# A change to a kernel

A Trainium2 kernel in Tile for eight cores. Each change is traced through the code before it is run; then its result is given, and at the end why.

## The inputs

From the reference program:

~~~python
D_MODEL = 1024
BATCH = 1
SEQ = 1024
DEPTH = 1
HEAD_DIM = 64
NSA_HEADS = 8
NSA_KV_GROUPS = 2
NSA_HPG = NSA_HEADS // NSA_KV_GROUPS
NSA_WIDTH = NSA_HEADS * HEAD_DIM
CMP_BLOCK = 32
CMP_STRIDE = 16
SLC_BLOCK = 64
SLC_TOPK = 16
WIN = 512
FORCE_SCORE = 1.0e4
DIL_HEADS = 8
DIL_WIDTH = DIL_HEADS * HEAD_DIM
DIL_PATTERNS = ((128, 1), (512, 4), (2048, 16))
Q_BLOCK = 128
RMS_EPS = 1e-6
N_ALIBI_HEADS = NSA_HEADS + DIL_HEADS
C_NSA_Q = NSA_WIDTH
C_NSA_KV = 6 * NSA_KV_GROUPS * HEAD_DIM
C_NSA_GATE = 3 * NSA_HEADS
C_NSA_Z = NSA_WIDTH
C_DIL_QKV = 3 * DIL_WIDTH
C_DIL_Z = DIL_WIDTH
C_MERGE = 2 * D_MODEL
C_IN = C_NSA_Q + C_NSA_KV + C_NSA_GATE + C_NSA_Z + C_DIL_QKV + C_DIL_Z + C_MERGE
kernel_name = 'nsa_dilated_hybrid_block'
_drawn_inputs = setup_float32
def setup_float32(seed: int = 0) -> dict:
    key = jax.random.key(0)
    ks = jax.random.split(key, 13)
    hd = HEAD_DIM
    def nrm(k, shape, scale):
        return jax.random.normal(k, shape, jnp.float32) * scale
    return {
        'x': nrm(ks[0], (BATCH, SEQ, D_MODEL), 1.0),
        'norm_g': 1.0 + nrm(ks[1], (DEPTH, D_MODEL), 0.05),
        'w_in': nrm(ks[2], (DEPTH, D_MODEL, C_IN), D_MODEL ** -0.5),
        'cmp_pos_k': nrm(ks[3], (DEPTH, CMP_BLOCK, hd), 0.1),
        'cmp_w1_k': nrm(ks[4], (DEPTH, CMP_BLOCK, hd, hd), (CMP_BLOCK * hd) ** -0.5),
        'cmp_w2_k': nrm(ks[5], (DEPTH, hd, hd), hd ** -0.5),
        'cmp_pos_v': nrm(ks[6], (DEPTH, CMP_BLOCK, hd), 0.1),
        'cmp_w1_v': nrm(ks[7], (DEPTH, CMP_BLOCK, hd, hd), (CMP_BLOCK * hd) ** -0.5),
        'cmp_w2_v': nrm(ks[8], (DEPTH, hd, hd), hd ** -0.5),
        'w_br_nsa': nrm(ks[9], (DEPTH, NSA_WIDTH, D_MODEL), NSA_WIDTH ** -0.5),
        'w_br_dil': nrm(ks[10], (DEPTH, DIL_WIDTH, D_MODEL), DIL_WIDTH ** -0.5),
        'w_out': nrm(ks[11], (DEPTH, D_MODEL, D_MODEL), D_MODEL ** -0.5),
        'final_g': 1.0 + nrm(ks[12], (D_MODEL,), 0.05),
    }
def setup_float32(seed=0):
    import zlib
    import numpy as np
    out = dict(_drawn_inputs(seed))
    spreads = {}
    factors = {'norm_g': 3.587, 'cmp_pos_k': 8.0, 'cmp_w1_k': 3.6, 'cmp_w2_k': 3.553, 'cmp_pos_v': 5.347}
    for name, (base, spread) in spreads.items():
        noise = np.random.default_rng([zlib.crc32(name.encode()), seed]).standard_normal(out[name].shape)
        drawn = base * np.exp(spread * noise) if base else spread * noise
        out[name] = __import__('jax').numpy.asarray(drawn.astype(out[name].dtype))
    for name, factor in factors.items():
        out[name] = (out[name] * factor).astype(out[name].dtype)
    return out
def setup_inputs():
    return {k: jnp.asarray(v).astype(jnp.bfloat16) for k, v in setup_float32(0).items()}
~~~

## The kernel

This version passes the check below.

~~~python
import ml_dtypes
import numpy as np
import concourse.bass as bass
import concourse.tile as tile
from concourse import mybir
BF = mybir.dt.bfloat16
H16 = mybir.dt.float16
F32 = mybir.dt.float32
ACT = mybir.ActivationFunctionType
ALU = mybir.AluOpType
AX = mybir.AxisListType
NEG = -1.0e30
GROUPS = [list(range(8))]
C_KV = 512
C_G = 1280
C_ZN = 1304
C_QD = 1816
C_KD = 2328
C_VD = 2840
C_ZD = 3352
C_MG = 3864
def input_shard_spec():
    return {"x": (None, ("core_a", "core_b", "hbm"), None)}
def _bf(a):
    return np.ascontiguousarray(np.asarray(a, np.float32).astype(ml_dtypes.bfloat16))
def _split3(v):
    v = np.asarray(v, np.float64)
    hi = v.astype(np.float16).astype(np.float64)
    mid = (v - hi).astype(np.float16).astype(np.float64)
    lo = (v - hi - mid).astype(np.float16).astype(np.float64)
    return hi, mid, lo
def _tables():
    s = 2.0 ** (-8.0 * np.arange(1, 17) / 16)
    s = s.astype(np.float32).astype(np.float64)
    pos = np.arange(1024)
    qtab = np.zeros((8, 2, 32, 1024))
    for c in range(8):
        for b in range(2):
            sl = s[2 * c + b]
            parts = _split3(sl)
            vp = _split3(-sl * pos)
            for i in range(3):
                qtab[c, b, i] = parts[i]
                qtab[c, b, 3 + i] = parts[i]
                qtab[c, b, 6 + i] = vp[i]
    def krows(kpos, sel):
        t = np.zeros((35, len(kpos)))
        t[0:3] = (kpos // 128) * 128
        t[3:6] = kpos % 128
        t[6:9] = 1.0
        t[32 + sel] = -64.0
        return t
    ktab = np.stack([krows(pos, 0), krows(pos, 1)])
    ctab = krows(np.arange(64) * 16 + 31, 2)
    q = np.arange(128)[:, None]
    u = np.arange(1024)[None, :]
    def mult(d):
        return (
            ((d >= 0) & (d <= 128)).astype(float)
            + ((d >= 0) & (d <= 512) & (d % 4 == 0))
            + ((d >= 0) & (d % 16 == 0))
        )
    a_dil = np.where(mult(q - (u - 896)) > 0, 0.0, NEG)
    m_dil = mult(u - q)
    masks = np.concatenate([a_dil, m_dil], axis=1)
    h = np.float16
    pair = (np.arange(128)[:, None] % 64 == np.arange(128)[None, :] % 64).astype(np.float32)
    return qtab.astype(h), ktab.astype(h), ctab.astype(h), _bf(masks), np.eye(128).astype(h), pair
DENSE = [[0], [1], [7, 2], [3, 6], [5, 4]]
WINDOW = [[1, 6], [7, 0], [3], [5, 4], [2]]
PE = mybir.EngineType.PE
SP = mybir.EngineType.SP
DVE = mybir.EngineType.DVE
ACTE = mybir.EngineType.Activation
def _layout(b):
    at, banks = {}, []
    for bi, kbs in enumerate(WINDOW if b == 1 else DENSE):
        off = 0
        for kb in kbs:
            r0 = kb - kb % 2
            r1 = min(8, kb + 5) if b == 1 else 8
            r1 += r1 % 2
            at[kb] = (bi, off, r0, r1)
            off += 64 * (r1 - r0)
        lo = 64 if kbs[0] % 2 else 0
        hi = off - (64 if b == 1 and kbs[-1] % 2 == 0 and kbs[-1] + 4 < 8 else 0)
        banks.append((kbs, lo, hi, off))
    return at, banks
def kernel(tc: tile.TileContext, ins: dict, outs: list) -> None:
    nc = tc.nc
    tabs = _tables()
    names = ("qtab_c", "ktab_c", "ctab_c", "masks_c", "eye_c", "pair_c")
    drams = [nc.inline_tensor(t, name=n) for t, n in zip(tabs, names)]
    with (
        tc.sbuf_pool(name="sb", bufs=1) as sb,
        tc.sbuf_pool(name="wk", bufs=2) as wk,
        tc.psum_pool(name="pb", bufs=2) as pb,
        tc.psum_pool(name="pp", bufs=2) as pp,
        tc.psum_pool(name="ps", bufs=2) as ps,
    ):
        _body(tc, nc, ins, outs, drams, sb, wk, pb, pp, ps)
def _body(tc, nc, ins, outs, drams, sb, wk, pb, pp, ps):
    region = tc.manual_schedule(engines={SP, PE})
    region.__enter__()
    x, w_in, out = ins["x"], ins["w_in"], outs[0]
    qtab, ktab, ctab, masks, eye, pair = drams
    wv = w_in[0].rearrange("(kt p) c -> p kt c", p=128)
    xo = sb.tile([128, 1024], BF, name="xo")
    nc.sync.dma_start(out=xo[:], in_=x[0])
    g8 = sb.tile([8, 128], BF, name="g8")
    nc.scalar.dma_start(out=g8[:], in_=ins["norm_g"][0].rearrange("(a b) -> a b", a=8))
    wkv = sb.tile([128, 8, 768], BF, name="wkv", tag="wkv")
    wh = sb.tile([128, 8, 192], BF, name="wh")
    nc.sync.dma_start(out=wkv[:, 0:4, :], in_=wv[:, 0:4, C_KV : C_KV + 768])
    pid = nc.sync.partition_id()
    def hcol(base):
        return bass.ds(base + pid * 64, 64)
    for i, base in enumerate([0, C_QD, C_KD]):
        nc.sync.dma_start(out=wh[:, :, i * 64 : (i + 1) * 64], in_=wv[:, :, hcol(base)])
    nc.sync.dma_start(out=wkv[:, 4:8, :], in_=wv[:, 4:8, C_KV : C_KV + 768])
    mhalf = sb.tile([128, 1], F32, name="mhalf")
    nc.vector.memset(mhalf[:], -0.5)
    ident_t = sb.tile([128, 128], H16, name="ident")
    ident = ident_t[:]
    nc.gpsimd.memset(ident, 1.0)
    nc.gpsimd.affine_select(
        ident, ident, pattern=[[-1, 128]], compare_op=ALU.is_equal, fill=0.0, base=0, channel_multiplier=1
    )
    zb = sb.tile([128, 1024], BF, name="zb")
    nc.vector.memset(zb[:], 0.0)
    junk = sb.tile([128, 1024], BF, name="junk")
    ssq = sb.tile([128, 2], F32, name="ssq")
    nc.scalar.activation(junk[:, 0:512], xo[:, 0:512], ACT.Square, scale=1.0 / 32, accum_out=ssq[:, 0:1])
    nc.vector.tensor_tensor_reduce(
        junk[:, 512:1024], xo[:, 512:1024], xo[:, 512:1024], 1.0 / 1024, 0.0, ALU.mult, ALU.add, ssq[:, 1:2]
    )
    ms = sb.tile([128, 1], F32, name="ms")
    nc.vector.tensor_scalar(ms[:], ssq[:, 0:1], ssq[:, 1:2], 1e-6, ALU.add, ALU.add)
    rstd = sb.tile([128, 1], F32, name="rstd")
    rstd_i = nc.gpsimd.tensor_tensor(rstd[:], ms[:], mhalf[:], ALU.pow)
    diag = sb.tile([128, 128], H16, name="diag")
    nc.vector.tensor_scalar(diag[:], ident, rstd[:], None, ALU.mult)
    gp = ps.tile([128, 512], F32, name="gp", tag="s")
    nc.tensor.matmul(gp[:, 0:8], lhsT=g8[:], rhs=ident[0:8, 0:8], start=True, stop=True)
    gT = sb.tile([128, 8], F32, name="gT")
    nc.vector.tensor_copy(gT[:], gp[:, 0:8])
    xT = sb.tile([128, 8, 128], H16, name="xT")
    for h in range(2):
        tp = pp.tile([128, 4, 128], F32, name="tp", tag="p")
        for i in range(4):
            kt = 4 * h + i
            nc.tensor.matmul(
                tp[:, i, :], lhsT=xo[:, kt * 128 : (kt + 1) * 128], rhs=diag[:], start=True, stop=True
            )
        nc.vector.tensor_tensor(
            xT[:, 4 * h : 4 * h + 2, :],
            tp[:, 0:2, :],
            gT[:, 4 * h : 4 * h + 2].unsqueeze(2).to_broadcast([128, 2, 128]),
            ALU.mult,
        )
        for i in (2, 3):
            nc.scalar.mul(xT[:, 4 * h + i, :], tp[:, i, :], gT[:, 4 * h + i : 4 * h + i + 1])
    wr = sb.tile([128, 8, 67], BF, name="wr")
    wz = sb.tile([128, 8, 128], BF, name="wz")
    qn = sb.tile([128, 1024], H16, name="qn")
    qd = sb.tile([128, 1024], H16, name="qd")
    kd = sb.tile([128, 1024], H16, name="kd")
    kc = sb.tile([128, 64], H16, name="kc")
    ks = sb.tile([128, 1024], H16, name="ks")
    kw = sb.tile([128, 1024], H16, name="kw")
    nc.vector.tensor_copy(qd[64:65, 0:1], xT[64:65, 5, 0:1])
    nc.sync.dma_start(out=qd[64:96, :], in_=qtab[bass.ds(pid, 1), 1].rearrange("a r c -> (a r) c"))
    nc.sync.dma_start(out=kd[64:99, :], in_=ktab[0])
    mk = sb.tile([128, 2048], BF, name="mk")
    nc.sync.dma_start(out=mk[:], in_=masks[:, :])
    a_dil = mk[:, 0:1024]
    m_dil = mk[:, 1024:2048]
    nc.sync.dma_start(out=wr[:, :, 0:64], in_=wv[:, :, hcol(C_VD)])
    for i, col in enumerate([hcol(C_ZN), hcol(C_ZD)]):
        nc.sync.dma_start(out=wz[:, :, i * 64 : (i + 1) * 64], in_=wv[:, :, col])
    wg = wv[:, :, C_G : C_G + 24].rearrange("p kt (b h) -> p kt b h", b=3)
    for b in range(3):
        nc.sync.dma_start(out=wr[:, :, 64 + b : 65 + b], in_=wg[:, :, b, bass.ds(pid, 1)])
    w1 = sb.tile([128, 32, 64], BF, name="w1")
    w2 = sb.tile([128, 64], BF, name="w2")
    pos = sb.tile([32, 128], BF, name="pos")
    nc.sync.dma_start(out=kc[64:99, :], in_=ctab[:, :])
    for i, n in enumerate(("k", "v")):
        p = slice(i * 64, (i + 1) * 64)
        nc.sync.dma_start(out=w1[p, :, :], in_=ins["cmp_w1_" + n][0].rearrange("l d e -> d l e"))
        nc.sync.dma_start(out=w2[p, :], in_=ins["cmp_w2_" + n][0])
        nc.sync.dma_start(out=pos[:, p], in_=ins["cmp_pos_" + n][0])
    nc.sync.dma_start(out=qn[64:96, :], in_=qtab[bass.ds(pid, 1), 0].rearrange("a r c -> (a r) c"))
    nc.sync.dma_start(out=ks[64:99, :], in_=ktab[0])
    nc.sync.dma_start(out=kw[64:99, :], in_=ktab[1])
    wmg = sb.tile([128, 8, 2048], BF, name="wmg")
    for n in (2, 3, 0, 1):
        nc.sync.dma_start(
            out=wmg[:, :, n * 512 : (n + 1) * 512], in_=wv[:, :, C_MG + n * 512 : C_MG + (n + 1) * 512]
        )
    wo = sb.tile([128, 8, 1024], BF, name="wo")
    nc.sync.dma_start(out=wo[:], in_=ins["w_out"][0].rearrange("(kt p) c -> p kt c", p=128))
    xr = sb.tile([128, 2, 512], BF, name="xr")
    fg = sb.tile([128, 512], BF, name="fg")
    for j in range(2):
        p = slice(64 * j, 64 * j + 64)
        c = slice(512 * j, 512 * j + 512)
        nc.sync.dma_start(out=xr[p], in_=x[0, :, c].rearrange("(h i) f -> i h f", h=2))
        nc.sync.dma_start(out=fg[p, :], in_=ins["final_g"][c].partition_broadcast(64))
    pairm = sb.tile([128, 128], F32, name="pairm")
    nc.sync.dma_start(out=pairm[:], in_=pair[:, :])
    a_slc_t = sb.tile([128, 1024], BF, name="a_slc")
    a_win_t = sb.tile([128, 640], BF, name="a_win")
    a_cmp_t = sb.tile([128, 512], BF, name="a_cmp")
    t_diag_t = sb.tile([128, 128], BF, name="t_diag")
    t_far_t = sb.tile([128, 128], BF, name="t_far")
    t_cmp_t = sb.tile([128, 1024], BF, name="t_cmp")
    t_dil_t = sb.tile([128, 1024], BF, name="t_dil")
    a_slc, a_win, a_cmp = a_slc_t[:], a_win_t[:], a_cmp_t[:]
    t_diag, t_far, t_cmp, t_dil = t_diag_t[:], t_far_t[:], t_cmp_t[:], t_dil_t[:]
    def tri(o, i, pattern, op, base, cm):
        nc.gpsimd.affine_select(o, i, pattern=pattern, compare_op=op, fill=NEG, base=base, channel_multiplier=cm)
    def build_masks():
        nc.gpsimd.memset(a_slc[:, 0:896], 0.0)
        nc.gpsimd.memset(a_win[:, 128:512], 0.0)
        tri(a_slc[:, 896:1024], zb[:, 0:128], [[-1, 128]], ALU.is_ge, 0, 1)
        tri(a_win[:, 512:640], zb[:, 0:128], [[-1, 128]], ALU.is_ge, 0, 1)
        tri(a_win[:, 0:128], zb[:, 0:128], [[1, 128]], ALU.is_gt, 0, -1)
        tri(t_diag, zb[:, 0:128], [[1, 128]], ALU.is_ge, 0, -1)
        tri(t_far, zb[:, 0:128], [[-1, 128]], ALU.is_gt, 0, 1)
        for i in range(8):
            tri(a_cmp[:, i * 64 : (i + 1) * 64], zb[:, 0:64], [[-16, 64]], ALU.is_ge, 128 * i - 31, 1)
        tri(t_cmp, zb[:], [[1, 1024]], ALU.is_ge, -31, -16)
        nc.gpsimd.tensor_scalar(t_dil, m_dil, 0.0, NEG, ALU.is_equal, ALU.mult)
    xa = [sb.tile([128, 8, 512], H16, name="xa%d" % i, tag="xa%d" % i) for i in range(2)]
    cT = sb.tile([128, 1056], H16, name="cT")
    vkv = sb.tile([128, 8, 128], H16, name="vkv")
    snd = sb.tile([128, 4, 8, 128], H16, name="snd", tag="snd")
    dump = ps.tile([128, 512], F32, name="dump", tag="s")
    def warm(n):
        for _ in range(n):
            nc.tensor.matmul(dump[:], lhsT=ident, rhs=xo[:, 0:512], start=True, stop=True)
    landed = [xa[0][:], xa[1][:], ks[0:64, :], kw[0:64, :], cT[:, 16:1040], vkv[:]]
    with tc.collective(replica_groups=GROUPS, shared_outs=landed, sems=6) as cc:
        sems = cc.sems
        for h in range(2):
            cc.remote_dma_broadcast_einops(
                xa[h][:],
                xT[:, 4 * h : 4 * h + 4, :].rearrange("p a b -> p (a b)"),
                remote_sem=sems[h],
                repeat="R p f -> S p R f",
            )
        pt4 = [pb.tile([128, 2, 512], F32, name="pt4%d" % i, tag="b") for i in range(2)]
        pv2 = pp.tile([128, 2, 2, 64], F32, name="pv2", tag="p")
        warm(2)
        wvv = wkv[:, :, 384:768].rearrange("p kt (j c) -> p kt j c", j=3)
        for kh in range(2):
            kts = range(4 * kh, 4 * kh + 4)
            for t, j in enumerate((2, 4, 0, 1)):
                for kt in kts:
                    nc.tensor.matmul(
                        pt4[t // 2][:, t % 2, 0:128],
                        lhsT=wkv[:, kt, j * 128 : (j + 1) * 128],
                        rhs=xT[:, kt, :],
                        start=kt == 0,
                        stop=kt == 7,
                        skip_group_check=True,
                    )
            for kt in kts:
                nc.tensor.matmul(
                    pv2[:].rearrange("p b g d -> p b (g d)"),
                    lhsT=xT[:, kt, :],
                    rhs=wvv[:, kt, 0:3:2, :],
                    start=kt == 0,
                    stop=kt == 7,
                    skip_group_check=True,
                )
            warm(4)
        kv4 = sb.tile([128, 4, 128], H16, name="kv4")
        kv2 = sb.tile([128, 2, 2, 64], H16, name="kv2")
        for i in range(2):
            nc.scalar.copy(kv4[:, 2 * i : 2 * i + 2, :], pt4[i][:, :, 0:128])
        nc.vector.tensor_copy(kv2[:], pv2[:])
        def dup(o, i):
            nc.vector.tensor_copy(o, i.unsqueeze(1).to_broadcast([o.shape[0], 4] + list(i.shape[1:])))
        for t in range(2):
            for g in range(2):
                dup(snd[0:64, t, 4 * g : 4 * g + 4, :], kv4[64 * g : 64 * g + 64, t, :])
        for t in range(2):
            for g in range(2):
                dup(snd[64 * t : 64 * t + 64, 2, 4 * g : 4 * g + 4, :], kv4[64 * g : 64 * g + 64, 2 + t, :])
        for g in range(2):
            dup(snd[:, 3, 4 * g : 4 * g + 4, :].rearrange("p h (b d) -> p h b d", b=2), kv2[:, :, g, :])
        for i, (o, src) in enumerate(
            (
                (ks[0:64, :].rearrange("p (r f) -> p r f", r=8), snd[0:64, 0]),
                (kw[0:64, :].rearrange("p (r f) -> p r f", r=8), snd[0:64, 1]),
                (cT[:, 16:1040].rearrange("p (r f) -> p r f", r=8), snd[:, 2]),
                (vkv[:], snd[:, 3]),
            )
        ):
            cc.remote_dma_broadcast_einops(o, src, remote_sem=sems[2 + i], rearrange="R p S f -> S p R f")
        for sem, dst in zip(sems, landed):
            cc.wait_inc(sem, 16, acquire=[dst])
    with tc.issue_after(rstd_i.ins):
        build_masks()
    nc.vector.memset(qd[96:99, :], 0.0)
    pq = [pp.tile([128, 512], F32, name="pq0", tag="p"), ps.tile([128, 512], F32, name="pq1", tag="s")]
    pkd = ps.tile([128, 512], F32, name="pkd", tag="s")
    for kt in range(8):
        for ch in range(2):
            rhs = xa[kt // 4][:, ch * 4 : (ch + 1) * 4, (kt % 4) * 128 : (kt % 4) * 128 + 128]
            nc.tensor.matmul(pq[ch][:], lhsT=wh[:, kt, 0:128], rhs=rhs, start=kt == 0, stop=kt == 7)
        for ch in range(2):
            rhs = xa[kt // 4][:, ch * 4 : (ch + 1) * 4, (kt % 4) * 128 : (kt % 4) * 128 + 128]
            nc.tensor.matmul(
                pkd[ch * 64 : (ch + 1) * 64, :], lhsT=wh[:, kt, 128:192], rhs=rhs, start=kt == 0, stop=kt == 7
            )
    for ch in range(2):
        c = slice(ch * 512, (ch + 1) * 512)
        nc.vector.tensor_scalar(qd[0:64, c], pq[ch][64:128, :], 0.125, None, ALU.mult)
        nc.scalar.copy(kd[0:64, c], pkd[64 * ch : 64 * ch + 64, :])
    for ch in range(2):
        nc.scalar.mul(qn[0:64, ch * 512 : (ch + 1) * 512], pq[ch][0:64, :], 0.125)
    region.__exit__(None, None, None)
    mx = sb.tile([128, 8, 4], F32, name="mx")
    nm = sb.tile([128, 8, 4], H16, name="nm")
    def rowmax(q, k, b, qb, nb, strip, s0):
        st = pb.tile([128, 1024], F32, name="st", tag="b")
        n = nb * 128
        k0 = (qb + 1) * 128 - n
        for c in range(0, n, 512):
            w = min(512, n - c)
            nc.tensor.matmul(
                st[:, c : c + w],
                lhsT=q[0:73, qb * 128 : (qb + 1) * 128],
                rhs=k[0:73, k0 + c : k0 + c + w],
                start=True,
                stop=True,
            )
        scr = wk.tile([128, 1024], BF, name="scr", tag="scr")
        nc.vector.tensor_tensor_reduce(
            scr[:, 0:n],
            st[:, 0:n],
            strip[:, s0 - n : s0],
            1.0 / 64,
            -3.0e38,
            ALU.add,
            ALU.max,
            mx[:, qb, b : b + 1],
        )
    def max_rows(q, b0, nbr, qc):
        rs = slice(4 * qc, 4 * qc + 4)
        m = mx[:, rs, b0 : b0 + nbr]
        nc.vector.scalar_tensor_tensor(nm[:, rs, b0 : b0 + nbr], m, -1.0e27, m, ALU.is_gt, ALU.mult)
        mt = ps.tile([128, 512], F32, name="mt", tag="s")
        for i in range(4):
            nc.tensor.matmul(
                mt[0:nbr, i * 128 : (i + 1) * 128],
                lhsT=nm[:, 4 * qc + i, b0 : b0 + nbr],
                rhs=ident,
                start=True,
                stop=True,
            )
        nc.scalar.copy(q[96 : 96 + nbr, qc * 512 : (qc + 1) * 512], mt[0:nbr, :])
    va = sb.tile([128, 3, 8, 65], H16, name="va")
    vc = sb.tile([64, 65], H16, name="vc")
    nc.gpsimd.memset(va[:, 0:2, :, 64:65], 4.0)
    nc.gpsimd.memset(va[:, 2:3, :, 64:65], 2.0)
    nc.gpsimd.memset(vc[:, 64:65], 4.0)
    for b in range(2):
        nc.gpsimd.tensor_copy(va[:, b, :, 0:64], vkv[:, :, b * 64 : (b + 1) * 64])
    tz = sb.tile([128, 2, 4, 3], F32, name="tz")
    tzT = sb.tile([128, 1024], F32, name="tzT")
    szT = sb.tile([128, 1024], F32, name="szT")
    def row_proj(q4):
        pr = pp.tile([128, 4, 128], F32, name="pr", tag="p")
        for a in range(4):
            for kt in range(8):
                nc.tensor.matmul(
                    pr[:, a, 0:67],
                    lhsT=xa[kt // 4][:, 4 * q4 + a, (kt % 4) * 128 : (kt % 4) * 128 + 128],
                    rhs=wr[:, kt, :],
                    start=kt == 0,
                    stop=kt == 7,
                )
        nc.scalar.copy(va[:, 2, 4 * q4 : 4 * q4 + 4, 0:64], pr[:, :, 0:64])
        for h in range(2):
            for par in range(2):
                nc.scalar.activation(
                    tz[64 * par : 64 * par + 64, h, 2 * q4 : 2 * q4 + 2, :],
                    pr[64 * h : 64 * h + 64, par : par + 3 : 2, 64:67],
                    ACT.Tanh,
                    scale=0.5,
                )
    def z_proj(ch):
        pz = pp.tile([128, 512], F32, name="pz", tag="p")
        for kt in range(8):
            rhs = xa[kt // 4][:, ch * 4 : (ch + 1) * 4, (kt % 4) * 128 : (kt % 4) * 128 + 128]
            nc.tensor.matmul(pz[:], lhsT=wz[:, kt, :], rhs=rhs, start=kt == 0, stop=kt == 7)
        c = slice(ch * 512, (ch + 1) * 512)
        nc.scalar.activation(tzT[:, c], pz[:], ACT.Tanh, scale=0.5)
        nc.vector.scalar_tensor_tensor(szT[:, c], tzT[:, c], 1.0, pz[:], ALU.add, ALU.mult)
    def compress():
        z65 = sb.tile([128, 65], H16, name="z65")
        nc.gpsimd.memset(z65[:], 0.0)
        pst = ps.tile([128, 512], F32, name="pst", tag="s")
        nc.tensor.matmul(pst[:, 0:32], lhsT=pos[:], rhs=ident[0:32, 0:32], start=True, stop=True)
        nc.vector.tensor_copy(cT[:, 0:16], pst[:, 0:16])
        nc.vector.tensor_copy(cT[:, 1040:1056], pst[:, 16:32])
        hp = pb.tile([128, 2, 512], F32, name="hp", tag="b")
        cv = cT[:].rearrange("p (n l) -> p n l", l=16)
        for l in range(-1, 32):
            for s in range(2):
                p = slice(64 * s, 64 * s + 64)
                if l < 0:
                    o, r = hp[p, s, 0:65], z65[p, :]
                elif l < 16:
                    o, r = hp[p, s, 0:64], cv[p, 0:64, l]
                else:
                    o, r = hp[p, s, 1:65], cv[p, 2:66, l - 16]
                nc.tensor.matmul(
                    o, lhsT=w1[p, max(l, 0), :], rhs=r, start=l < 0, stop=l == 31, skip_group_check=True
                )
        cb = sb.tile([128, 2], F32, name="cb")
        hb = sb.tile([128, 63], F32, name="hb")
        for s in range(2):
            p = slice(64 * s, 64 * s + 64)
            nc.vector.tensor_copy(cb[p, :], hp[p, s, 0:65:64])
        for s in range(2):
            p = slice(64 * s, 64 * s + 64)
            nc.vector.tensor_scalar(hb[p], hp[p, s, 1:64], cb[p, 0:1], cb[p, 1:2], ALU.add, ALU.add)
        hsq = sb.tile([128, 63], F32, name="hsq")
        nc.vector.tensor_tensor(hsq[:], hb[:], hb[:], ALU.mult)
        nc.vector.tensor_scalar(hsq[:], hsq[:], 0.044715, 1.0, ALU.mult, ALU.add)
        nc.vector.tensor_tensor(hsq[:], hsq[:], hb[:], ALU.mult)
        ht = sb.tile([128, 63], F32, name="ht")
        nc.scalar.activation(ht[:], hsq[:], ACT.Tanh, scale=0.7978845608028654)
        nc.vector.tensor_scalar(ht[:], ht[:], 0.5, 0.5, ALU.mult, ALU.add)
        hg = sb.tile([128, 63], H16, name="hg")
        nc.vector.tensor_tensor(hg[:], ht[:], hb[:], ALU.mult)
        cp = pb.tile([128, 2, 512], F32, name="cp", tag="b")
        nc.tensor.matmul(cp[0:64, 0, 0:63], lhsT=w2[0:64, :], rhs=hg[0:64, :], start=True, stop=True)
        nc.tensor.matmul(cp[0:63, 1, 0:64], lhsT=hg[64:128, :], rhs=w2[64:128, :], start=True, stop=True)
        nc.vector.memset(kc[0:64, 63:64], 0.0)
        nc.vector.tensor_copy(kc[0:64, 0:63], cp[0:64, 0, 0:63])
        nc.vector.tensor_copy(vc[0:63, 0:64], cp[0:63, 1, 0:64])
    def cmp_max(qc):
        rs = slice(4 * qc, 4 * qc + 4)
        cm = ps.tile([128, 4, 64], F32, name="cm", tag="s")
        for i in range(4):
            qb = 4 * qc + i
            nc.tensor.matmul(
                cm[:, i, :], lhsT=qn[0:73, qb * 128 : (qb + 1) * 128], rhs=kc[0:73, :], start=True, stop=True
            )
        cms = wk.tile([128, 4, 64], F32, name="cms", tag="cms")
        nc.vector.scalar_tensor_tensor(
            cms[:],
            cm[:],
            1.0 / 64,
            a_cmp[:, qc * 256 : (qc + 1) * 256].rearrange("p (a b) -> p a b", a=4),
            ALU.mult,
            ALU.add,
        )
        nc.vector.tensor_reduce(mx[:, rs, 2:3], cms[:], AX.X, ALU.max)
    oacc = sb.tile([128, 2, 4, 64], F32, name="oacc")
    obd = sb.tile([128, 2, 4, 64], H16, name="obd")
    obn = sb.tile([128, 2, 4, 64], H16, name="obn")
    gate_of = {0: 1, 1: 2, 2: 0}
    def halves(t, h):
        return t.rearrange("p (r h i) -> p r h i", h=2, i=64)[:, :, h, :]
    ptd = [sb.tile([128, 2560], BF, name="ptd%d" % i) for i in range(2)]
    ptw = [sb.tile([128, 2560], BF, name="ptw%d" % i) for i in range(2)]
    ptc = [sb.tile([64, 512], BF, name="ptc%d" % i) for i in range(2)]
    for b, tiles in ((0, ptd), (1, ptw)):
        at, banks = _layout(b)
        for t in tiles:
            for bi, (kbs, lo, hi, off) in enumerate(banks):
                if lo:
                    nc.gpsimd.memset(t[:, bi * 512 : bi * 512 + lo], 0.0)
                if hi < off:
                    nc.gpsimd.memset(t[:, bi * 512 + hi : bi * 512 + off], 0.0)
    class Attend:
        def __init__(self, q, k, b, h):
            self.q, self.k, self.b, self.h = q, k, b, h
            self.pt = {0: ptd, 3: ptd, 1: ptw, 2: ptc}[b][h]
            self.at, self.banks = _layout(b)
            if b == 2:
                self.at, self.banks = {0: (0, 0, 0, 8)}, [([0], 0, 512, 512)]
            self.np = 64 if b == 2 else 128
            self.op = None
        def scores(self, bi):
            b, h, np_ = self.b, self.h, self.np
            kbs, lo, hi, _ = self.banks[bi]
            qh = halves(self.q[0:99, :], h)
            if bi % 2 and b != 3:
                sp = pb.tile([128, 512], F32, name="sp2", tag="b")
            else:
                sp = pp.tile([128, 512], F32, name="sp", tag="p")
            for kb in kbs:
                _, off, r0, r1 = self.at[kb]
                if b != 2:
                    off += 64 * (kb - r0)
                    r0 = kb
                    if b == 1:
                        r1 = min(8, kb + 5)
                n = r1 - r0
                so = sp[0:np_, off : off + 64 * n].rearrange("p (r i) -> p r i", i=64)
                nc.tensor.matmul(
                    so, lhsT=self.k[0:99, kb * 128 : kb * 128 + np_], rhs=qh[:, r0:r1, :], start=True, stop=True
                )
                adds = []
                if b == 3:
                    adds.append((0, n, halves(t_dil, h)[:, 0:n, :]))
                elif b == 2:
                    adds.append((0, n, halves(t_cmp, h)))
                else:
                    adds.append((0, 1, t_diag[:, 64 * h : 64 * h + 64].unsqueeze(1)))
                    if b == 1 and kb + 4 < 8:
                        adds.append((n - 1, n, t_far[:, 64 * h : 64 * h + 64].unsqueeze(1)))
                for c0, c1, m in adds:
                    nc.tensor.matmul(
                        so[:, c0:c1, :],
                        lhsT=ident[:, 0:np_],
                        rhs=m,
                        start=False,
                        stop=True,
                        skip_group_check=True,
                    )
            base = bi * 512
            nc.scalar.activation(self.pt[0:np_, base + lo : base + hi], sp[0:np_, lo:hi], ACT.Exp)
            if b == 3:
                for kb in kbs:
                    _, off, r0, r1 = self.at[kb]
                    o = base + off + 64 * (kb - r0)
                    pv = self.pt[:, o : o + 64 * (r1 - kb)].rearrange("p (r i) -> p r i", i=64)
                    nc.vector.tensor_tensor(pv, pv, halves(m_dil, h)[:, 0 : r1 - kb, :], ALU.mult)
        def values(self, j):
            if self.op is None:
                self.op = ps.tile([128, 4, 65], F32, name="op", tag="s")
            kp = 63 if self.b == 2 else 128
            kbs = [kb for kb, (_, _, r0, r1) in self.at.items() if r0 <= 2 * j < r1]
            for wi, kb in enumerate(kbs):
                bi, off, r0, _ = self.at[kb]
                o = 512 * bi + off + 64 * (2 * j - r0)
                v = vc[0:63, :] if self.b == 2 else va[:, {0: 0, 1: 1, 3: 2}[self.b], kb, :]
                nc.tensor.matmul(
                    self.op[:, j, :],
                    lhsT=self.pt[0:kp, o : o + 128],
                    rhs=v,
                    start=wi == 0,
                    stop=wi == len(kbs) - 1,
                )
        def finish(self, first=False, last=False):
            op, b, h = self.op, self.b, self.h
            r = wk.tile([128, 4, 1], F32, name="r", tag="r", bufs=4)
            nc.vector.tensor_scalar(r[:], op[:, :, 64:65], 1e-30, None, ALU.max)
            nc.vector.reciprocal(r[:], r[:])
            rb = r[:].to_broadcast([128, 4, 64])
            if b == 3:
                nc.vector.tensor_tensor(obd[:, h], op[:, :, 0:64], rb, ALU.mult)
                return
            g = gate_of[b]
            nc.vector.scalar_tensor_tensor(r[:], tz[:, h, :, g : g + 1], 1.0, r[:], ALU.add, ALU.mult)
            if first:
                nc.vector.tensor_tensor(oacc[:, h], op[:, :, 0:64], rb, ALU.mult)
            else:
                t = wk.tile([128, 4, 64], F32, name="t", tag="t")
                nc.vector.tensor_tensor(t[:], op[:, :, 0:64], rb, ALU.mult)
                o = obn if last else oacc
                nc.vector.tensor_tensor(o[:, h], oacc[:, h], t[:], ALU.add)
    def transposed(ob, h, p):
        to = ps.tile([128, 4, 128], H16, name="to", tag="s")
        for j in range(4):
            nc.tensor.transpose(to[p, j, :], ob[:, h, j, :], ident)
        return to[p].rearrange("p j (a i) -> p (j a) i", a=2)
    tmg = sb.tile([128, 16, 128], BF, name="tmg")
    smg = sb.tile([128, 16, 128], BF, name="smg")
    def merge_gate(n):
        pm = pp.tile([128, 4, 128], F32, name="pm", tag="p")
        for d in range(4):
            c0 = n * 512 + d * 128
            for kt in range(8):
                nc.tensor.matmul(
                    pm[:, d, :], lhsT=wmg[:, kt, c0 : c0 + 128], rhs=xT[:, kt, :], start=kt == 0, stop=kt == 7
                )
        c = slice(4 * n, 4 * n + 4)
        nc.scalar.activation(tmg[:, c], pm[:], ACT.Tanh, scale=0.5)
        nc.gpsimd.tensor_scalar(smg[:, c], tmg[:, c], 0.5, 0.5, ALU.mult, ALU.add)
    for qb in range(8):
        rowmax(qd, kd, 3, qb, qb + 1, a_dil, 1024)
        if qb % 4 == 3:
            max_rows(qd, 3, 1, qb // 4)
    for h in range(2):
        row_proj(h)
    compress()
    for h in range(2):
        z_proj(h)
    for qb in range(8):
        rowmax(qn, ks, 0, qb, qb + 1, a_slc, 1024)
        rowmax(qn, kw, 1, qb, min(qb + 1, 5), a_win, 640)
        if qb % 4 == 3:
            cmp_max(qb // 4)
            max_rows(qn, 0, 3, qb // 4)
    oTd = sb.tile([128, 8, 128], H16, name="oTd")
    orcd = sb.tile([128, 8, 128], H16, name="orcd")
    oTn = [sb.tile([128, 8, 64], H16, name="oTn%d" % h) for h in range(2)]
    orcn = [sb.tile([128, 8, 64], H16, name="orcn%d" % h) for h in range(2)]
    ya = [sb.tile([128, 8, 512], BF, name="ya%d" % h, tag=("wkv", "snd")[h]) for h in range(2)]
    landed = [orcd[64:128], orcn[0][0:64], orcn[1][0:64], ya[0][:], ya[1][:]]
    wbr = []
    for i, n in enumerate(("nsa", "dil")):
        w = sb.tile([128, 4, 1024], BF, name="wbr_" + n, tag="xa%d" % i)
        nc.sync.dma_start(out=w[:], in_=ins["w_br_" + n][0].rearrange("(j p) c -> p j c", p=128))
        wbr.append(w)
    md = sb.tile([128, 8, 128], H16, name="md")
    with tc.collective(replica_groups=GROUPS, shared_outs=landed, sems=5) as cc:
        sems = cc.sems
        def send(i, o, src):
            cc.remote_dma_broadcast_einops(o, src, remote_sem=sems[i], rearrange="R p S f -> S p R f")
            cc.wait_inc(sems[i], 16, acquire=[o])
        for h in range(2):
            a = Attend(qd, kd, 3, h)
            for bi in range(5):
                a.scores(bi)
            for j in range(4):
                a.values(j)
            a.finish()
            to = transposed(obd, h, slice(64, 128))
            nc.vector.tensor_tensor(oTd[64:128, :, 64 * h : 64 * h + 64], to, halves(szT[64:128, :], h), ALU.mult)
        send(0, orcd[64:128], oTd[64:128])
        for n in (2, 3, 0, 1):
            merge_gate(n)
        def ship(h):
            to = transposed(obn, h, slice(0, 64))
            nc.vector.tensor_tensor(oTn[h][0:64], to, halves(szT[0:64, :], h), ALU.mult)
            send(1 + h, orcn[h][0:64], oTn[h][0:64])
        pd = pb.tile([128, 8, 128], F32, name="pd", tag="b")
        def branch_dil(ds):
            if 0 in ds:
                nc.vector.tensor_copy(orcd[0:64, 1:8:2, :], orcd[64:128, 0:8:2, :])
            for d in ds:
                for j in range(4):
                    nc.tensor.matmul(
                        pd[:, d, :],
                        lhsT=wbr[1][:, j, d * 128 : (d + 1) * 128],
                        rhs=orcd[:, 2 * j + 1, :],
                        start=j == 0,
                        stop=j == 3,
                    )
            d = slice(ds[0], ds[-1] + 1)
            nc.vector.tensor_tensor(md[:, d], pd[:, d], smg[:, 8 + ds[0] : 9 + ds[-1], :], ALU.mult)
        class Tail:
            def __init__(self, h):
                self.h = h
                self.hs = slice(64 * h, 64 * h + 64)
            def stack(self):
                o = orcn[self.h]
                nc.vector.tensor_copy(o[64:128, 0:8:2, :], o[0:64, 1:8:2, :])
            def branch(self):
                self.pn = ps.tile([128, 8, 64], F32, name="pn", tag="s")
                for d in range(8):
                    for j in range(4):
                        nc.tensor.matmul(
                            self.pn[:, d, :],
                            lhsT=wbr[0][:, j, d * 128 : (d + 1) * 128],
                            rhs=orcn[self.h][:, 2 * j, :],
                            start=j == 0,
                            stop=j == 3,
                        )
            def merge(self):
                mt_ = wk.tile([128, 8, 64], H16, name="mt_", tag="mt_")
                self.mT = wk.tile([128, 8, 64], H16, name="mT", tag="mT")
                for d in (slice(0, 4), slice(4, 8)):
                    nc.vector.tensor_tensor(mt_[:, d], self.pn[:, d], smg[:, d, self.hs], ALU.mult)
                    nc.vector.tensor_tensor(self.mT[:, d], mt_[:, d], md[:, d, self.hs], ALU.add)
            def residual(self):
                self.po = pp.tile([128, 512], F32, name="po", tag="p")
                nc.tensor.matmul(
                    self.po[:], lhsT=ident, rhs=xr[:, self.h], start=True, stop=False, skip_group_check=True
                )
            def project(self):
                for kt in range(8):
                    for j in range(2):
                        nc.tensor.matmul(
                            self.po[64 * j : 64 * j + 64, :],
                            lhsT=self.mT[:, kt, :],
                            rhs=wo[:, kt, j * 512 : (j + 1) * 512],
                            start=False,
                            stop=kt == 7,
                            skip_group_check=True,
                        )
            def norm(self):
                h = self.h
                s2 = wk.tile([128, 1], F32, name="s2", tag="s2")
                nc.scalar.activation(
                    junk[:, 512 * h : 512 * h + 512], self.po[:], ACT.Square, scale=1.0 / 32, accum_out=s2[:]
                )
                pq_ = ps.tile([128, 512], F32, name="pq_", tag="s")
                nc.tensor.matmul(pq_[:, 0:1], lhsT=pairm[:], rhs=s2[:], start=True, stop=True)
                m2 = wk.tile([128, 1], F32, name="m2", tag="m2")
                nc.vector.tensor_scalar(m2[:], pq_[:, 0:1], 1e-6, None, ALU.add)
                r2 = wk.tile([128, 1], F32, name="r2", tag="r2")
                nc.gpsimd.tensor_tensor(r2[:], m2[:], mhalf[:], ALU.pow)
                y = wk.tile([128, 512], BF, name="y", tag="y")
                nc.vector.scalar_tensor_tensor(y[:], self.po[:], r2[:], fg[:], ALU.mult, ALU.mult)
                cc.remote_dma_broadcast_einops(
                    ya[h][:], y[:], remote_sem=sems[3 + h], repeat="R p f -> S p R f"
                )
                cc.wait_inc(sems[3 + h], 16, acquire=[ya[h][:]])
            def store(self):
                h = self.h
                ov = out[0].rearrange("(r h i) (j f) -> h j i r f", h=2, i=64, j=2)
                nc.sync.dma_start(out=ov[h, 0], in_=ya[h][0:64])
                nc.scalar.dma_start(out=ov[h, 1], in_=ya[h][64:128])
        with tc.manual_schedule(engines={PE, DVE, ACTE}):
            c, s_, w = ([Attend(qn, k, b, h) for h in range(2)] for k, b in ((kc, 2), (ks, 0), (kw, 1)))
            tl = [Tail(0), Tail(1)]
            c[0].scores(0)
            s_[0].scores(0)
            s_[0].scores(1)
            for j in range(4):
                c[0].values(j)
            c[0].finish(True)
            for bi in (2, 3, 4):
                s_[0].scores(bi)
            for j in range(4):
                w[0].scores(j)
                s_[0].values(j)
            w[0].scores(4)
            s_[0].finish()
            c[1].scores(0)
            branch_dil(range(0, 4))
            s_[1].scores(0)
            w[0].values(0)
            w[0].values(1)
            s_[1].scores(1)
            w[0].values(2)
            w[0].values(3)
            w[0].finish(False, True)
            s_[1].scores(2)
            branch_dil(range(4, 8))
            s_[1].scores(3)
            ship(0)
            for j in range(4):
                c[1].values(j)
            s_[1].scores(4)
            c[1].finish(True)
            for j in range(4):
                w[1].scores(j)
                s_[1].values(j)
            w[1].scores(4)
            s_[1].finish()
            tl[0].stack()
            tl[0].branch()
            tl[0].merge()
            tl[0].residual()
            for j in range(4):
                w[1].values(j)
            w[1].finish(False, True)
            ship(1)
            tl[0].project()
            tl[1].stack()
            tl[1].branch()
            tl[1].residual()
            tl[1].merge()
            tl[0].norm()
            tl[1].project()
            tl[1].norm()
            tl[0].store()
            tl[1].store()
~~~

## The check

Each version is built for the chip and then run in the instruction-level simulator with its race detector on. The run must end, and the outputs must be finite and agree with the reference within bounds. A version can fail by a data race, a semaphore race, a deadlock, NaN or inf, wrong values, a read of memory that it has not written, or a refusal by the build. The simulator fills memory that was never written with NaN and refuses most reads of bytes that still belong to an earlier tile. Tile gives a tile its slot at its first write; tiles of one tag take their slots in the order in which the code first writes them, while other ready work may be reordered; a deadlock over slots is found when the kernel is built.

## Change 1, to the kernel above

~~~diff
--- before.py
+++ after.py
@@ -117,7 +117,6 @@
         return bass.ds(base + pid * 64, 64)
     for i, base in enumerate([0, C_QD, C_KD]):
         nc.sync.dma_start(out=wh[:, :, i * 64 : (i + 1) * 64], in_=wv[:, :, hcol(base)])
-    nc.sync.dma_start(out=wkv[:, 4:8, :], in_=wv[:, 4:8, C_KV : C_KV + 768])
     mhalf = sb.tile([128, 1], F32, name="mhalf")
     nc.vector.memset(mhalf[:], -0.5)
     ident_t = sb.tile([128, 128], H16, name="ident")
@@ -168,7 +167,38 @@
     kc = sb.tile([128, 64], H16, name="kc")
     ks = sb.tile([128, 1024], H16, name="ks")
     kw = sb.tile([128, 1024], H16, name="kw")
-    nc.vector.tensor_copy(qd[64:65, 0:1], xT[64:65, 5, 0:1])
+    dump = ps.tile([128, 512], F32, name="dump", tag="s")
+    def warm(n):
+        for _ in range(n):
+            nc.tensor.matmul(dump[:], lhsT=ident, rhs=xo[:, 0:512], start=True, stop=True)
+    pt4 = [pb.tile([128, 2, 512], F32, name="pt4%d" % i, tag="b") for i in range(2)]
+    pv2 = pp.tile([128, 2, 2, 64], F32, name="pv2", tag="p")
+    wvv = wkv[:, :, 384:768].rearrange("p kt (j c) -> p kt j c", j=3)
+    def kv_half(kh):
+        kts = range(4 * kh, 4 * kh + 4)
+        for t, j in enumerate((2, 4, 0, 1)):
+            for kt in kts:
+                nc.tensor.matmul(
+                    pt4[t // 2][:, t % 2, 0:128],
+                    lhsT=wkv[:, kt, j * 128 : (j + 1) * 128],
+                    rhs=xT[:, kt, :],
+                    start=kt == 0,
+                    stop=kt == 7,
+                )
+        for kt in kts:
+            nc.tensor.matmul(
+                pv2[:].rearrange("p b g d -> p b (g d)"),
+                lhsT=xT[:, kt, :],
+                rhs=wvv[:, kt, 0:3:2, :],
+                start=kt == 0,
+                stop=kt == 7,
+            )
+    warm(2)
+    kv_half(0)
+    warm(2)
+    nc.vector.tensor_copy(wkv[0:1, 4, 0:1], dump[0:1, 0:1])
+    warm(8)
+    nc.sync.dma_start(out=wkv[:, 4:8, :], in_=wv[:, 4:8, C_KV : C_KV + 768])
     nc.sync.dma_start(out=qd[64:96, :], in_=qtab[bass.ds(pid, 1), 1].rearrange("a r c -> (a r) c"))
     nc.sync.dma_start(out=kd[64:99, :], in_=ktab[0])
     mk = sb.tile([128, 2048], BF, name="mk")
@@ -236,10 +266,6 @@
     cT = sb.tile([128, 1056], H16, name="cT")
     vkv = sb.tile([128, 8, 128], H16, name="vkv")
     snd = sb.tile([128, 4, 8, 128], H16, name="snd", tag="snd")
-    dump = ps.tile([128, 512], F32, name="dump", tag="s")
-    def warm(n):
-        for _ in range(n):
-            nc.tensor.matmul(dump[:], lhsT=ident, rhs=xo[:, 0:512], start=True, stop=True)
     landed = [xa[0][:], xa[1][:], ks[0:64, :], kw[0:64, :], cT[:, 16:1040], vkv[:]]
     with tc.collective(replica_groups=GROUPS, shared_outs=landed, sems=6) as cc:
         sems = cc.sems
@@ -250,32 +276,37 @@
                 remote_sem=sems[h],
                 repeat="R p f -> S p R f",
             )
-        pt4 = [pb.tile([128, 2, 512], F32, name="pt4%d" % i, tag="b") for i in range(2)]
-        pv2 = pp.tile([128, 2, 2, 64], F32, name="pv2", tag="p")
-        warm(2)
-        wvv = wkv[:, :, 384:768].rearrange("p kt (j c) -> p kt j c", j=3)
-        for kh in range(2):
-            kts = range(4 * kh, 4 * kh + 4)
-            for t, j in enumerate((2, 4, 0, 1)):
-                for kt in kts:
+        for h in range(2):
+            cc.wait_inc(sems[h], 16, acquire=[xa[h][:]])
+        pq = [pp.tile([128, 512], F32, name="pq0", tag="p"), ps.tile([128, 512], F32, name="pq1", tag="s")]
+        pkd = ps.tile([128, 512], F32, name="pkd", tag="s")
+        nc.vector.memset(qd[96:99, :], 0.0)
+        def xcols(ch, kt):
+            return xa[kt // 4][:, ch * 4 : (ch + 1) * 4, (kt % 4) * 128 : (kt % 4) * 128 + 128]
+        def q_half(ch, kh):
+            for kt in range(4 * kh, 4 * kh + 4):
+                nc.tensor.matmul(pq[ch][:], lhsT=wh[:, kt, 0:128], rhs=xcols(ch, kt), start=kt == 0, stop=kt == 7)
+        def k_half(kh):
+            for kt in range(4 * kh, 4 * kh + 4):
+                for ch in range(2):
                     nc.tensor.matmul(
-                        pt4[t // 2][:, t % 2, 0:128],
-                        lhsT=wkv[:, kt, j * 128 : (j + 1) * 128],
-                        rhs=xT[:, kt, :],
+                        pkd[ch * 64 : (ch + 1) * 64, :],
+                        lhsT=wh[:, kt, 128:192],
+                        rhs=xcols(ch, kt),
                         start=kt == 0,
                         stop=kt == 7,
-                        skip_group_check=True,
                     )
-            for kt in kts:
-                nc.tensor.matmul(
-                    pv2[:].rearrange("p b g d -> p b (g d)"),
-                    lhsT=xT[:, kt, :],
-                    rhs=wvv[:, kt, 0:3:2, :],
-                    start=kt == 0,
-                    stop=kt == 7,
-                    skip_group_check=True,
-                )
-            warm(4)
+        k_half(0)
+        q_half(0, 0)
+        q_half(1, 0)
+        k_half(1)
+        q_half(0, 1)
+        kv_half(1)
+        q_half(1, 1)
+        for ch in range(2):
+            c = slice(ch * 512, (ch + 1) * 512)
+            nc.scalar.copy(kd[0:64, c], pkd[64 * ch : 64 * ch + 64, :])
+            nc.vector.tensor_scalar(qd[0:64, c], pq[ch][64:128, :], 0.125, None, ALU.mult)
         kv4 = sb.tile([128, 4, 128], H16, name="kv4")
         kv2 = sb.tile([128, 2, 2, 64], H16, name="kv2")
         for i in range(2):
@@ -300,26 +331,10 @@
             )
         ):
             cc.remote_dma_broadcast_einops(o, src, remote_sem=sems[2 + i], rearrange="R p S f -> S p R f")
-        for sem, dst in zip(sems, landed):
+        for sem, dst in list(zip(sems, landed))[2:]:
             cc.wait_inc(sem, 16, acquire=[dst])
     with tc.issue_after(rstd_i.ins):
         build_masks()
-    nc.vector.memset(qd[96:99, :], 0.0)
-    pq = [pp.tile([128, 512], F32, name="pq0", tag="p"), ps.tile([128, 512], F32, name="pq1", tag="s")]
-    pkd = ps.tile([128, 512], F32, name="pkd", tag="s")
-    for kt in range(8):
-        for ch in range(2):
-            rhs = xa[kt // 4][:, ch * 4 : (ch + 1) * 4, (kt % 4) * 128 : (kt % 4) * 128 + 128]
-            nc.tensor.matmul(pq[ch][:], lhsT=wh[:, kt, 0:128], rhs=rhs, start=kt == 0, stop=kt == 7)
-        for ch in range(2):
-            rhs = xa[kt // 4][:, ch * 4 : (ch + 1) * 4, (kt % 4) * 128 : (kt % 4) * 128 + 128]
-            nc.tensor.matmul(
-                pkd[ch * 64 : (ch + 1) * 64, :], lhsT=wh[:, kt, 128:192], rhs=rhs, start=kt == 0, stop=kt == 7
-            )
-    for ch in range(2):
-        c = slice(ch * 512, (ch + 1) * 512)
-        nc.vector.tensor_scalar(qd[0:64, c], pq[ch][64:128, :], 0.125, None, ALU.mult)
-        nc.scalar.copy(kd[0:64, c], pkd[64 * ch : 64 * ch + 64, :])
     for ch in range(2):
         nc.scalar.mul(qn[0:64, ch * 512 : (ch + 1) * 512], pq[ch][0:64, :], 0.125)
     region.__exit__(None, None, None)
@@ -385,13 +400,16 @@
                     stop=kt == 7,
                 )
         nc.scalar.copy(va[:, 2, 4 * q4 : 4 * q4 + 4, 0:64], pr[:, :, 0:64])
+        t3 = wk.tile([128, 4, 3], F32, name="t3", tag="t3")
+        nc.scalar.activation(t3[:], pr[:, :, 64:67], ACT.Tanh, scale=0.5)
         for h in range(2):
             for par in range(2):
-                nc.scalar.activation(
+                nc.gpsimd.tensor_scalar(
                     tz[64 * par : 64 * par + 64, h, 2 * q4 : 2 * q4 + 2, :],
-                    pr[64 * h : 64 * h + 64, par : par + 3 : 2, 64:67],
-                    ACT.Tanh,
-                    scale=0.5,
+                    t3[64 * h : 64 * h + 64, par : par + 3 : 2, :],
+                    1.0,
+                    None,
+                    ALU.add,
                 )
     def z_proj(ch):
         pz = pp.tile([128, 512], F32, name="pz", tag="p")
@@ -554,14 +572,17 @@
         def finish(self, first=False, last=False):
             op, b, h = self.op, self.b, self.h
             r = wk.tile([128, 4, 1], F32, name="r", tag="r", bufs=4)
-            nc.vector.tensor_scalar(r[:], op[:, :, 64:65], 1e-30, None, ALU.max)
-            nc.vector.reciprocal(r[:], r[:])
+            if b in (0, 1):
+                nc.vector.reciprocal(r[:], op[:, :, 64:65])
+            else:
+                nc.vector.tensor_scalar(r[:], op[:, :, 64:65], 1e-30, None, ALU.max)
+                nc.vector.reciprocal(r[:], r[:])
             rb = r[:].to_broadcast([128, 4, 64])
             if b == 3:
                 nc.vector.tensor_tensor(obd[:, h], op[:, :, 0:64], rb, ALU.mult)
                 return
             g = gate_of[b]
-            nc.vector.scalar_tensor_tensor(r[:], tz[:, h, :, g : g + 1], 1.0, r[:], ALU.add, ALU.mult)
+            nc.vector.scalar_tensor_tensor(r[:], r[:], 1e30, tz[:, h, :, g : g + 1], ALU.min, ALU.mult)
             if first:
                 nc.vector.tensor_tensor(oacc[:, h], op[:, :, 0:64], rb, ALU.mult)
             else:
@@ -637,8 +658,6 @@
             send(1 + h, orcn[h][0:64], oTn[h][0:64])
         pd = pb.tile([128, 8, 128], F32, name="pd", tag="b")
         def branch_dil(ds):
-            if 0 in ds:
-                nc.vector.tensor_copy(orcd[0:64, 1:8:2, :], orcd[64:128, 0:8:2, :])
             for d in ds:
                 for j in range(4):
                     nc.tensor.matmul(
@@ -668,12 +687,13 @@
                             start=j == 0,
                             stop=j == 3,
                         )
-            def merge(self):
-                mt_ = wk.tile([128, 8, 64], H16, name="mt_", tag="mt_")
-                self.mT = wk.tile([128, 8, 64], H16, name="mT", tag="mT")
-                for d in (slice(0, 4), slice(4, 8)):
-                    nc.vector.tensor_tensor(mt_[:, d], self.pn[:, d], smg[:, d, self.hs], ALU.mult)
-                    nc.vector.tensor_tensor(self.mT[:, d], mt_[:, d], md[:, d, self.hs], ALU.add)
+            def merge(self, a):
+                if a == 0:
+                    self.mt_ = wk.tile([128, 8, 64], H16, name="mt_", tag="mt_")
+                    self.mT = wk.tile([128, 8, 64], H16, name="mT", tag="mT")
+                d = slice(4 * a, 4 * a + 4)
+                nc.vector.tensor_tensor(self.mt_[:, d], self.pn[:, d], smg[:, d, self.hs], ALU.mult)
+                nc.vector.tensor_tensor(self.mT[:, d], self.mt_[:, d], md[:, d, self.hs], ALU.add)
             def residual(self):
                 self.po = pp.tile([128, 512], F32, name="po", tag="p")
                 nc.tensor.matmul(
@@ -728,16 +748,17 @@
                 w[0].scores(j)
                 s_[0].values(j)
             w[0].scores(4)
+            nc.vector.tensor_copy(orcd[0:64, 1:8:2, :], orcd[64:128, 0:8:2, :])
             s_[0].finish()
             c[1].scores(0)
             branch_dil(range(0, 4))
-            s_[1].scores(0)
             w[0].values(0)
             w[0].values(1)
-            s_[1].scores(1)
+            s_[1].scores(0)
             w[0].values(2)
             w[0].values(3)
             w[0].finish(False, True)
+            s_[1].scores(1)
             s_[1].scores(2)
             branch_dil(range(4, 8))
             s_[1].scores(3)
@@ -750,20 +771,22 @@
                 w[1].scores(j)
                 s_[1].values(j)
             w[1].scores(4)
-            s_[1].finish()
             tl[0].stack()
             tl[0].branch()
-            tl[0].merge()
-            tl[0].residual()
+            s_[1].finish()
             for j in range(4):
                 w[1].values(j)
             w[1].finish(False, True)
+            tl[0].merge(0)
+            tl[0].residual()
             ship(1)
+            tl[0].merge(1)
             tl[0].project()
+            tl[1].residual()
             tl[1].stack()
             tl[1].branch()
-            tl[1].residual()
-            tl[1].merge()
+            tl[1].merge(0)
+            tl[1].merge(1)
             tl[0].norm()
             tl[1].project()
             tl[1].norm()
~~~

### Trace

1. The hunks in order.
 - The `wkv[:, 4:8, :]` load leaves its early place on SP.
 - The `qd[64:65, 0:1]` copy goes. `dump`, `pt4`, `pv2` and `wvv` move up. `kv_half(0)`, `warm(2)`, a DVE copy `dump` -> `wkv[0:1, 4, 0:1]`, `warm(8)` and the late load are added. `skip_group_check` goes from the kv matmuls.
 - Inside the first collective, `sems[0]` and `sems[1]` are waited early. `pq`, `pkd`, the `qd[96:99]` memset, `k_half` and `q_half` move in, beside `kv_half(1)`; the tail waits use `[2:]`.
 - `row_proj`: new `t3` (wk, bufs 2); `tz` is now written by GpSimd as tanh+1.
 - `finish`: direct reciprocal for b 0 and 1; a `min 1e30` replaces the `+1`.
 - The `orcd` copy moves out of `branch_dil`.
 - `merge` splits in two; the final PE/DVE/ACT order changes, touching tags `s`, `p`, `b`.

2. wkv load. Does anything read kt 4..7 before it lands? `kv_half(0)` uses `range(0, 4)`, loaded by the first `wkv[:, 0:4, :]` DMA. `kv_half(1)` comes after the late DMA in program order and reads 4..7, so Tile gives it a RAW edge. The gate copy writes element (0, 4, 0) and the DMA overwrites it (WAW). The gate's value is a finished `start=True, stop=True` product of `ident` and `xo`, finite. Closed.

3. Can the gate hang SP? SP is manual: the first `wkv` half and `wh`, then the gated DMA, then `qd`, `kd`, `mk` and the rest. The gate needs DVE, which needs PE's second `warm(2)`, which needs `kv_half(0)`, which needs `xT` and the first wkv half. `xT` needs `xo`, `g8` and `rstd`; none of these is behind the gate on SP. `warm(8)` waits (WAR) for the one-element read only. No cycle. Without the deleted copy, `qd[64:65]` is still fully written by the `qd[64:96, :]` DMA.

4. PSUM slots. `pb` has 2x2 banks, `pp` 2, `ps` 2: eight.
 - Tag `s` by first write: `gp`, `dump`, `pkd` (from `k_half(0)`), `pq1` (from `q_half(1, 0)`). `gp` frees after the `gT` copy; `dump`'s last use is `warm(8)`, earlier on PE. `pkd` and `pq1` take those two slots and live until the evacuations; no other `s` tile starts in between.
 - Tag `p`: two `tp`, then `pv2`, `pq0`. Both `tp` free once `xT` is built, which the remote sends also need.
 - Tag `b`: the two `pt4` only.
 `tile()` order lists `pq1` before `pkd`, but the slot is taken at the first write, and nothing is pinned to a slot. Closed.

5. Accumulation without `skip_group_check`. `pt4[t // 2][:, t % 2, 0:128]`: index `t % 2` steps 512 fp32, one 2 KiB bank, so the four groups and `pv2` sit in five banks. The Trainium skill's PSUM page says `first_mm` clears the one bank across the written quadrants, so no group clears another. Between halves only the banks of `dump`, `pkd` and `pq` are touched. `pkd` holds two groups, on partitions 0-63 and 64-127: different quadrants. For kt=0 start is set, for 3 and 4 neither flag, for 7 stop. Could a group check object to interleaving? `pq` and `pkd` interleave with no skip too, one open group per bank and quadrant set, so the check has nothing to find on this reading.

6. Early waits. `wait_inc(sems[h], 16, acquire=[xa[h][:]])` now precedes the sends on `sems[2..5]`. Can cores wait in a ring? Each core's xa sends read only its own `xT`, and are issued before its waits. The later sends need `kv_half(1)`, which sits behind `q_half` and so behind xa; xa needs nothing from the later sends. Each semaphore is still waited once for 16: `[2:]` drops exactly the two already waited. Matmuls read `xa` only after its acquire. No ring, no double wait.

7. Projections. k: `k_half(0)`, `k_half(1)`; q0: 0 then 1; q1: 0, then `kv_half(1)`, then 1. Every group sees kt 0..7 once, in order. The `kd` and `qd` copies follow; `qn` reads `pq` after the collective, before `pp`/`ps` are reused. `qd[96:99]` is zeroed before `rowmax` reads rows to 72 and before `max_rows` writes row 96. Closed.

8. `row_proj`. `t3` is [128, 4, 3]; `par : par + 3 : 2` gives 0,2 or 1,3: shape [64, 2, 3], matching `tz`. For q4=1, h=1, par=0: `tz[0:64, 1, 2:4]` from `t3[64:128]`, as before. All eight pieces cover `tz`. GpSimd touches SBUF only: `t3` is SBUF, written by ACT from PSUM. Is a 64-partition shift legal on GpSimd? The Trainium skill describes core k working on its own 16 partitions for ordinary compute, and does not say that differing in/out starts are refused; starts 0 and 64 are quadrant boundaries. This stays an open risk. Consecutive Pool pieces do not read each other's output, so the Q7 ordering warning does not bite.

9. Space for `t3`: 48 bytes, 64 padded, twice: 128. The other tiles, padded to 32 bytes: up to `xT` 24480; to `pos` 46560; `wmg`, `wo` 95712; to `t_dil` 108256; `xa`, `cT`, `vkv`, `snd`, `kv4`, `kv2` 138528; to `szT` 150304; compress 151392; `oacc`, `obd`, `obn`, `ptd`, `ptw`, `ptc` 178016; `tmg`, `smg`, `oTd`, `orcd`, `oTn`, `orcn`, `md` 196448; wk 14656, giving 211104. Plus 128 is 211232, under about 208 KiB. Fits.

10. `finish`. Before: (tanh+1)*r. Now: min(r, 1e30)*tz with tz = tanh+1. Equal. `tz` has no other reader. For b 0 and 1 the diagonal key is always kept and the row maximum subtracted, so the denominator is near 4 or more and the reciprocal is finite. For b 2, queries below 31 have zero denominators; that branch keeps the `1e-30` clamp: r = 1e30, gated at most 2e30, times 0 is 0. The b 3 path is unchanged.

11. `orcd` copy now stands after `w[0].scores(4)`, before `s_[0].finish()`; `branch_dil(range(0, 4))` comes later and reads rows 0:64 at odd slots, already written. It waits on peers' send 0, which every core issues before this region. No cycle.

12. Final order, tag `s`: `s_[1].op` and `pn0` are live together after `tl[0].branch()`. `s_[1].finish()` follows at once, freeing one for `w[1].op`; `w[1].finish` frees it for `to` in `ship(1)` while `pn0` lives until `merge(1)`. PE's transposes wait for DVE's `w[1].finish`, which precedes `merge(0)` on DVE. Then `pn1`, `pq_`, `pq_` find slots. At most two are live.

13. Tags `p` and `b`, and merge. `po0`, `po1` take `p` after the last `sp` is exponentiated. `pd` holds one `b` slot from `branch_dil(0..4)` to `(4..8)`; `sp2` in `s_[1].scores(1)` uses the other. `merge(0)` makes `mt_`, `mT`; `merge(1)` fills 4..7; `project` follows both. `md` is complete before either. `oacc[:, 1]` keeps its order c, s, w. Closed.

14. Weighing. No fault was traced. The riskiest new accesses are `kv_half(1)` on the late wkv load, closed by the DMA standing before it in program order, and the GpSimd partition shift, which no line closes beyond aligned starts and SBUF operands. The forecast is a pass, with a build refusal as the main alternative.

Verdict before the run: it passes the check (chance of passing: 82 in 100).

### Result

The version passed the check.

## Why change 1 passed

A near version failed with a data race:

~~~text
concourse.bass_interp.WorkerRaceCondition: Worker process crashed during simulation: 1 (exit code 1)
Worker 1 raised bass_rust.RaceCondition: Multi-core race on xa0_252: prior op issued by core 0, current op issued by core 0 (detected on core 0)
READ(xa0_252) without proper synchronization with prior op WRITE(xa0_252) that updates collective_0_88 to 2, but this READ only waited on collective_0_88 >= 0.
[cut]
~~~

From that version to this one:

~~~diff
--- before.py
+++ after.py
@@ -277,4 +277,6 @@
                 repeat="R p f -> S p R f",
             )
+        for h in range(2):
+            cc.wait_inc(sems[h], 16, acquire=[xa[h][:]])
         pq = [pp.tile([128, 512], F32, name="pq0", tag="p"), ps.tile([128, 512], F32, name="pq1", tag="s")]
         pkd = ps.tile([128, 512], F32, name="pkd", tag="s")
@@ -330,5 +332,5 @@
         ):
             cc.remote_dma_broadcast_einops(o, src, remote_sem=sems[2 + i], rearrange="R p S f -> S p R f")
-        for sem, dst in zip(sems, landed):
+        for sem, dst in list(zip(sems, landed))[2:]:
             cc.wait_inc(sem, 16, acquire=[dst])
     with tc.issue_after(rstd_i.ins):
~~~

The change moves the q/k projections, which read `xa`, inside the collective, ahead of the final wait loop. That is the weakest place. `xa[h]` is filled by all eight cores: each `remote_dma_broadcast_einops` with `repeat=` is a push that adds 2 to every receiver's `sems[h]`, so 16 means every slice has arrived.

The deciding rule: by default, as it is called here, `cc.wait_inc` executes nothing. It declares the coming count; this core's later accesses of the buffer in `acquire=` wait for it, its earlier ones do not. So its place in program order decides who is protected.

Here `cc.wait_inc(sems[h], 16, acquire=[xa[h][:]])` stands before `k_half(0)`, the first reader through `xcols`. In the near version the only declarations for `xa` were in `for sem, dst in zip(sems, landed):`, after those matmuls. Its message agrees: a write that updates `collective_0_88` to 2, and a read of `xa0_252` that waited only for `>= 0`. The message does not name the instructions; the reader is likely the first matmul of `k_half(0)`.

`[2:]` then leaves each semaphore declared once. Before the change the projections stood after the whole `with` block, so the closing loop already covered them.

The late half of `wkv` is also ordered: its DMA precedes `kv_half(1)`.

The trace in hindsight. The forecast was right. Step 6 decided it: "Matmuls read `xa` only after its acquire" is exactly what the near version lacked. Step 14 did not rank that access among the riskiest.



Recounted: the SBUF total is 196448 + 14656 + 128 = 211232 bytes against about 212,800, and the eight `tz` pieces cover the tile.

The pass settles, for build and simulator, the two open points: the dropped `skip_group_check` in step 5 and the 64-partition shift on GpSimd in step 8. Both had rested on a guess about the rules of build or simulator. Neither is thereby shown on a chip.

To carry over. When readers of a remotely written buffer move earlier inside a collective, check that the `wait_inc` naming that buffer in `acquire=` still stands before the first reader, and that each semaphore's count is declared only once.
